# A change to a kernel

A Trainium2 kernel in Tile. Each change is traced through the code before it is run; then its result is given, and at the end why.

## The inputs

From the reference program:

~~~python
D_MODEL = 1024
BATCH = 1
SEQ = 1024
DEPTH = 2
DEC_BATCH = 8
DEC_SEQ = 8
PAST_LEN = 8192
PAGE_SIZE = 128
N_EVEN = (DEPTH + 1) // 2
N_ODD = DEPTH // 2
POOL_WINDOWS = (2, 4, 8, 16)
N_POOL_GROUPS = len(POOL_WINDOWS)
D_POOL = D_MODEL // 2
POOL_GROUP = D_POOL // N_POOL_GROUPS
POOL_BUF = max(POOL_WINDOWS) - 1
D_CONF = D_MODEL // 2
CONF_WIDTH = 31
D_GCONV = D_MODEL
GCONV_WIDTH = 3
D_FF = 2816
FFN_CONV_WIDTH = 3
N_MEM = 256
N_MEM_HEADS = 4
MEM_HEAD_DIM = D_MODEL // N_MEM_HEADS
RMS_EPS = 1e-6
LN_EPS = 1e-5
NORM_MIX_PRE, NORM_MIX_POST, NORM_X_PRE, NORM_X_POST, NORM_FFN_PRE, NORM_FFN_POST, NORM_MEM = range(7)
N_NORMS = 7
kernel_name = 'hybrid_pool_conformer_shortconv_decoder_step'
~~~

The reference program's inputs, by name, type and shape:

~~~text
x_prompt: float32 [1, 1024, 1024]
x_sample: float32 [8, 8, 1024]
state_pool: float32 [1, 8, 15, 512]
state_conf: float32 [1, 8, 30, 512]
state_gconv: float32 [1, 8, 2, 1024]
state_ffn: float32 [2, 8, 2, 2816]
cache_mem_k: float32 [2, 8, 256, 4, 256]
cache_mem_v: float32 [2, 8, 256, 4, 256]
mem_prompt: float32 [1, 256, 1024]
norm_gains: float32 [2, 7, 1024]
w_in_even: float32 [1, 1024, 1536]
w_pool: float32 [1, 4, 128, 128]
pool_scale: float32 [1, 512]
conf_w: float32 [1, 31, 512]
conf_b: float32 [1, 512]
conf_ln_g: float32 [1, 512]
conf_ln_b: float32 [1, 512]
w_out_even: float32 [1, 1024, 1024]
w_in_odd: float32 [1, 1024, 3072]
gconv_w: float32 [1, 3, 1024]
w_out_odd: float32 [1, 1024, 1024]
w_mem_q: float32 [2, 1024, 1024]
w_mem_k: float32 [2, 1024, 1024]
w_mem_v: float32 [2, 1024, 1024]
w_mem_o: float32 [2, 1024, 1024]
w_ffn_gate: float32 [2, 1024, 2816]
w_ffn_up: float32 [2, 1024, 2816]
ffn_conv_w: float32 [2, 3, 2816]
ffn_conv_b: float32 [2, 2816]
w_ffn_down: float32 [2, 2816, 1024]
~~~

## The kernel

This version passes the check below. Parts that the changes do not touch are left out, as marked.

~~~python
import concourse.bass as bass
import concourse.tile as tile
from concourse import mybir
F32 = mybir.dt.float32
F32R = mybir.dt.float32r
I32 = mybir.dt.int32
AF = mybir.ActivationFunctionType
ALU = mybir.AluOpType
AX = mybir.AxisListType
P = 128
D = 1024
KC = 8
NP = 512
NS = 64
# ... lines 15 to 22 left out
NM = 256
# ... lines 24 to 40 left out
class Half:
    def __init__(self, i):
        self.i = i
        self.n = NP if i == 0 else N2
        if i == 0:
            self.banks = [(0, NP)]
        else:
            self.banks = [(0, HB), (HB, HB)]
# ... lines 49 to 58 left out
class Times:
# ... lines 60 to 62 left out
    def __init__(self):
# ... lines 64 to 68 left out
        self.held = {"vector": [], "gpsimd": []}
# ... lines 70 to 89 left out
    def start(self, engine, outs, ins):
# ... lines 91 to 93 left out
        for a in outs:
# ... lines 95 to 98 left out
    def port(self, engine, t, ns):
        for a, b in self.held["gpsimd" if engine == "vector" else "vector"][-100:]:
            if a <= t < b:
                t = b
        self.held[engine].append((t, t + ns))
        return t
    def run(self, engine, ns, outs, ins, port=False):
        t = self.start(engine, outs, ins)
# ... lines 107 to 117 left out
        for a in outs:
            self.note(a, t, engine)
class Engine:
# ... lines 121 to 156 left out
    def __getattr__(self, op):
        f = getattr(self.eng, op)
        def call(*args, **kw):
            aps = [a for a in args if hasattr(a, "tensor")]
            outs = [kw["out"]] if "out" in kw else [aps.pop(0)]
            if "accum_out" in kw:
                outs.append(kw["accum_out"])
# ... lines 164 to 166 left out
            self.times.run(self.name, self.cost(op, outs[0], ins, kw), outs, ins,
# ... lines 168 to 177 left out
        self.name, self.live, self.freed, self.times = name, tk.live, tk.freed, tk.times
        self.live[name] = self.live.get(name, 0) + 1
# ... lines 180 to 189 left out
        self.slots = [None] * 4
# ... lines 191 to 202 left out
        self.slots = [None] * 4
class Ops:
    def __init__(self, tk, n, name, made=KC):
        self.tk, self.n, self.name, self.made, self.started = tk, n, name, made, False
        self.slots = [None] * KC
# ... lines 208 to 211 left out
    def clear(self):
        self.slots = [None] * KC
# ... lines 214 to 222 left out
class Trunk:
    def __init__(self, tc, t, pools):
        self.tc, self.t = tc, t
        self.times = Times()
        self.live, self.freed = {}, []
# ... lines 228 to 231 left out
        self.order, self.raw, self.ready = [], [], []
        self.n_load = self.n_split = self.n_used = 0
# ... lines 234 to 239 left out
    def slack(self, engine, most=None):
        while self.times.free[engine] - self.now > (BACKLOG if most is None else most):
            yield "step"
    def after(self, *aps):
        while self.now < max(self.times.ready(a) for a in aps) + MARGIN:
            yield "step"
    def pipe(self, n, stages, cond=None, src=None):
        done = [0] * len(stages)
        times = [[0.0] * n for _ in stages]
        while done[-1] < n:
# ... lines 250 to 263 left out
                some = True
            yield None if some else "step"
    def s(self, shape, dt, name):
        if self.count() >= NSLOT["s"]:
            raise RuntimeError("slots: %s for %s" % ({k: n for k, n in self.live.items() if n}, name))
        return Slot(self, shape, dt, name)
    def count(self):
        return sum(self.live.values())
    def room(self, n):
        return self.count() + n + max(2, sum(th.reserve + th.keep for th in self.threads)) <= NSLOT["s"]
    def tt(self, n=594, name="t"):
        return self.times.tile(self.T.tile([P, n], F32, tag="t", name=name), "t", NSLOT["t"])
    def bank(self, shape=(P, 512), name="b"):
        return self.times.tile(self.B.tile(list(shape), F32, tag="b", name=name, bufs=BANKS), "b", BANKS)
    def const(self, name, i, n=1):
        off = CONST_COLS[name][0]
        return self.cst[:, off + i:off + i + n]
    def gain(self, l, g, c):
        return self.const("gain", (l * 7 + g) * 8 + c)
    def load_to(self, i):
        while self.n_load < min(i, len(self.order)):
            w = self.times.tile(self.W.tile([P, 1024], F32, tag="w", name="wraw"), "w", NSLOT["w"])
            self.nc.sync.dma_start(w, self.t["w"][_INDEX[self.order[self.n_load]]])
            self.raw.append(w)
            self.n_load += 1
    def split_to(self, i):
        nc = self.nc
        while self.n_split < min(i, len(self.order)):
            self.load_to(self.n_split + 1)
            w = self.raw.pop(0)
            if self.order[self.n_split][0] in WHOLE:
                self.ready.append(w)
                self.n_split += 1
                continue
            hi = self.times.tile(self.W.tile([P, 1024], F32R, tag="w", name="whi"), "w", NSLOT["w"])
            nc.scalar.activation(out=hi, in_=w, func=AF.Copy)
            unit = self.order[self.n_split]
            self.n_split += 1
            if unit in self.kept:
                self.ready.append([hi, unit])
                continue
            lo = self.times.tile(self.W.tile([P, 1024], F32R, tag="w", name="wlo"), "w", NSLOT["w"])
            nc.vector.tensor_tensor(out=lo, in0=w, in1=hi.bitcast(F32), op=ALU.subtract)
            self.ready.append([hi, lo])
            if unit[0] in KEPT:
                self.kept[unit] = self.DR.tile([P, 1024], F32, name="lo_%s_%d" % unit)
                nc.gpsimd.dma_start(self.kept[unit], lo.bitcast(F32))
    def take(self, unit):
        nc = self.nc
        assert self.order[self.n_used] == unit
        self.n_used += 1
        self.split_to(self.n_used)
        while (self.n_split < self.n_used - 1 + MUST and self.raw
               and self.times.ready(self.raw[0]) <= self.now + SPLIT_BACKLOG):
            self.split_to(self.n_split + 1)
        self.load_to(self.n_used - 1 + AHEAD[0] + AHEAD[1])
        for w in self.ready[:LOW_AHEAD]:
            if isinstance(w, list) and isinstance(w[1], tuple):
                lo = self.times.tile(self.W.tile([P, 1024], F32R, tag="w", name="wlo"), "w", NSLOT["w"])
                nc.sync.dma_start(lo.bitcast(F32), self.kept[w[1]])
                w[1] = lo
        return self.ready.pop(0)
    def background(self):
        some = False
        for rank in range(3):
            if rank == 1:
                some = self.background_splits() or some
            for th, gen in [(x, g) for x in self.turn for g in x.bg if self.rank.get(g, 0) == rank]:
                while True:
                    try:
                        r = next(gen)
                    except StopIteration:
                        th.bg.remove(gen)
                        break
                    if r == "step":
                        break
                    some = True
        return some
    def background_splits(self):
        some = False
        free = self.times.free
        while (self.raw and self.n_split < self.n_used + AHEAD[0] and self.times.ready(self.raw[0]) <= self.now
               and max(free["vector"], free["scalar"]) - self.now <= SPLIT_BACKLOG):
            self.split_to(self.n_split + 1)
            some = True
        return some
    def can_run(self, th):
        w = th.want
        if w is None:
            return True
        if w == "bg":
            return not th.bg
        if w[0] == "wait":
            return w[1]()
        if w[0] == "slots":
            return self.count() + w[1] + sum(x.keep for x in self.threads) <= NSLOT["s"]
        raise ValueError(w)
    def schedule(self, script):
        idle = 0
        for i, th in enumerate(script):
            self.turn = sorted(self.threads, key=lambda x: script.index(x, i) if x in script[i:] else len(script))
            phase = th.phase
            while th.phase == phase:
                if self.can_run(th):
                    th.want = next(th.gen)
                    if th.want == "phase":
                        th.want = None
                        th.phase += 1
                    elif th.want == "pe":
                        th.want = None
                    else:
                        continue
                    self.background()
                    idle = 0
                else:
                    idle = 0 if self.background() else idle + 1
                    self.idle(100)
                    if idle > 2000:
                        raise RuntimeError(
                            "stuck: %s, %s" % ([(x.name, x.phase, x.want, len(x.bg)) for x in self.threads],
                                               {k: n for k, n in self.live.items() if n}))
    def mm3(self, out, w, x, start, stop):
        nc = self.nc
        nc.tensor.matmul(out, lhsT=w[0], rhs=x[0], start=start, stop=False)
        nc.tensor.matmul(out, lhsT=w[0], rhs=x[1], start=False, stop=False)
        nc.tensor.matmul(out, lhsT=w[1], rhs=x[0], start=False, stop=stop)
    @staticmethod
    def wk(w, k):
        return w[0][:, k * P:(k + 1) * P], w[1][:, k * P:(k + 1) * P]
    def proj(self, w, xs, H):
        out = []
        for o, n in H.banks:
            b = self.bank()
            for k in range(KC):
                if xs.made <= k:
                    self.wait_made(xs, k)
                x = xs[k]
                self.mm3(b[:, :n], self.wk(w, k), (x[:, 0, o:o + n], x[:, 1, o:o + n]), k == 0, k == KC - 1)
                if k in MID:
# ... lines 403 to 408 stand in the diff
            if xs.made > k:
                return
            self.idle(100)
        raise RuntimeError("stuck at a chunk")
    def started(self, xs):
        if xs.made >= READY and self.count() + KC - xs.made <= NSLOT["s"]:
            xs.started = True
        return xs.started
    def split(self, dst, src):
        nc = self.nc
        nc.scalar.activation(out=dst[:, 0], in_=src, func=AF.Copy)
        nc.vector.tensor_tensor(out=dst[:, 1], in0=src, in1=dst[:, 0].bitcast(F32), op=ALU.subtract)
    def rstd_gen(self, acc, n, out, dim, eps):
        nc = self.nc
        offs = []
        o = 0
        while o < n:
            offs.append((o, min(P, n - o)))
            o += P
        nt = len(offs)
        yield from self.after(acc)
        ps = self.bank(name="psum_s")
        for j, (o, m) in enumerate(offs):
            o = o + m - P
            nc.tensor.matmul(ps[:, j:j + 1], lhsT=acc[:, o:o + P], rhs=self.ones[:, 0:1])
        r = self.rsqrt(ps[:, :nt], nt, dim, eps)
        yield from self.after(r)
        for o, m in self.spans(n):
            pb = self.bank(name="psum_r") if out is not None else self.norm_bank()
            for i in range(o // P, -(-(o + m) // P)):
                w = min(P, o + m - i * P)
                nc.tensor.matmul(pb[:, i * P - o:i * P - o + w], lhsT=r[:, i:i + 1].to_broadcast([P, P]),
                                 rhs=self.ident[:, P - w:], start=True, stop=True)
            if out is not None:
                nc.scalar.activation(out=out[:, o:o + m], in_=pb[:, :m], func=AF.Copy)
        yield
        return (pb if out is None else out)[:, :n]
    def norm_bank(self):
        return self.times.tile(self.B.tile([P, 512], F32, tag="n", name="psum_n"), "n", 1)
    def rs(self, n):
        return self.tt(name="rs") if n > 512 else None
    @staticmethod
    def spans(n):
        return [(o, min(512, n - o)) for o in range(0, n, 512)]
# ... lines 453 to 468 left out
    def square_add(self, acc, src, n, c, before=None):
# ... lines 470 to 478 left out
    def prenorm_gen(self, H, l, g, ops, x, acc=None):
        nc, n = self.nc, H.n
        if acc is None:
            acc = self.tt(name="acc")[:, :n]
            yield from self.pipe(KC, self.squares(acc, x, n), src=lambda c: x[c])
        r = yield from self.rstd_gen(acc, n, self.rs(n), D, RMS_EPS)
        hs = {}
        def gained(c):
# ... lines 487 to 489 left out
            ops[c]
        def high(c):
            nc.scalar.activation(out=ops[c][:, 0], in_=hs[c], func=AF.Copy)
        def low(c):
            nc.vector.tensor_tensor(out=ops[c][:, 1], in0=hs.pop(c), in1=ops[c][:, 0].bitcast(F32), op=ALU.subtract)
            ops.made = c + 1
        yield from self.pipe(KC, [("vector", gained), ("scalar", high), ("vector", low)],
                             lambda: self.room(1) or ops.started and self.count() < NSLOT["s"])
# ... lines 498 to 508 left out
    def postnorm_gen(self, H, l, g, x, y, acc, y_out=None):
# ... lines 510 to 519 left out
                nc.sync.dma_start(y_out[:, c - 1:c + 1, :], x.pair(c // 2))
        stages = [("vector", gained), ("vector", add)]
        acc2 = None
        if y_out is None:
            acc2 = self.tt(name="acc")[:, :n]
            stages += self.squares(acc2, x, n)
        yield from self.pipe(KC, stages)
        y.clear()
        return acc2
    def chain_gen(self, H, l, g, y, acc, l2, g2, ops, src, dst, y_out=None):
        x = Chunks(self, H.n, "x")
        while not self.room(4):
            yield "step"
        self.load_x(x, src)
        acc2 = yield from self.postnorm_gen(H, l, g, x, y, acc, y_out)
        if y_out is None:
            for i in range(4):
                self.nc.sync.dma_start(dst[:, 2 * i:2 * i + 2, :], x.pair(i))
            yield from self.prenorm_gen(H, l2, g2, ops, x, acc2)
        x.clear()
    def load_x(self, x, src):
        for i in range(4):
            self.nc.sync.dma_start(x.pair(i), src[:, 2 * i:2 * i + 2, :])
    def out_proj(self, th, H, name, ops, y, acc):
        nc = self.nc
        added = None
        for c in range(KC):
            w = self.take((name, c))
            banks = self.proj(w, ops, H)
            yc = y[c]
            for b, (o, n) in zip(banks, H.banks):
                nc.scalar.activation(out=yc[:, o:o + n], in_=b[:, :n], func=AF.Copy)
            added = self.square_add(acc[:, :H.n], yc, H.n, c, added)
            yield "pe"
        added()
        ops.clear()
    def even_in(self, th, H, ops, cat):
        nc = self.nc
        us = [None] * 4
        cbs = [self.s([P, 2, H.n], F32, "cb") for _ in range(2)]
        ready = [0] * 4
        L = CW - 1
        th.bg.append(self.conv_gen(H, us, cbs, ready))
        self.rank[th.bg[-1]] = CONV_RANK + H.i
# ... lines 564 to 574 stand in the diff
            u = self.s([P, L + NP + NB * (L + 8) if H.i else L + NP], F32, "u")
            us_ = None
            if H.i == 0:
                nc.gpsimd.memset(u[:, 0:L], 0.0)
            else:
                nc.gpsimd.tensor_copy(out=u[:, 0:L], in_=self.carry_u[:, c, :])
                us_ = u[:, L + NP:].rearrange("p (b t) -> p b t", t=L + 8)
                nc.sync.dma_start(us_[:, :, 0:L], self.t["st_conf"][:, c])
            for bi, bo, n, to, kind in H.pieces:
                dst, like = u[:, L + to:L + to + n], lambda a: a
                if kind == "s":
                    dst, like = us_[:, :, L:], lambda a: a.rearrange("p (b t) -> p b t", t=8)
                nc.vector.tensor_tensor(out=dst, in0=like(b1[bi][:, bo:bo + n]), in1=like(sg[:, to:to + n]),
                                        op=ALU.mult)
            b1 = b2 = None
            if H.i == 0:
                nc.gpsimd.tensor_copy(out=self.carry_u[:, c, :], in_=u[:, NP:NP + L])
            else:
                nc.gpsimd.dma_start(self.t["o_conf_p"][:, c], u[:, NP:NP + L])
                nc.gpsimd.dma_start(self.t["o_conf_s"][:, c], us_[:, :, 8:])
            us[c] = (u, u[:, :L + NP], us_)
            del u
            yield "phase"
        pls = []
        for g in range(4):
            yield ("slots", 1)
            w = self.take(("in_even", g))
            b1 = self.proj(w, ops, H)
            pls.append(self.s([P, 2, H.n], F32R, "pl"))
            self.pool_chunk(th, H, g, b1, pls)
            yield "pe"
        ops.clear()
        yield "phase"
        yield "bg"
        if H.i == 0:
            self.wpool = self.s([P, 2, 4, P], F32R, "wpool")
            self.split(self.wpool.t, self.wp)
        for g in range(4):
            yield ("slots", 1)
            sc = self.const("pool_scale", g)
            x, c = pls[g], cat[g]
            for o, n in H.banks:
                b = self.bank()
                self.mm3(b[:, :n], (self.wpool[:, 0, g, :], self.wpool[:, 1, g, :]),
# ... lines 619 to 626 left out
    def pool_chunk(self, th, H, g, banks, pls):
# ... lines 628 to 630 left out
        bufs = [self.tt(name="sa")[:, :PB + NP]]
# ... lines 632 to 641 left out
        for bi, bo, n, to, kind in H.pieces:
            src = banks[bi][:, bo:bo + n]
# ... lines 644 to 654 left out
        outs = [pd[:, :NP]] if H.i == 0 else [pd[:, :NP], pd[:, NP:N2].rearrange("p (b t) -> p b t", t=8)]
        for (e, bufs), out, n in zip(parts, outs, (PB + NP, PB + 8)):
            src, d, i = e, 1, 0
            while d < w:
# ... lines 659 to 677 left out
    def conv_gen(self, H, us, cbs, ready):
        left, gens = list(CONV_ORDER), []
        while left or gens:
            while left and len(gens) < 2 and us[left[0]] is not None and self.times.ready(us[left[0]][1]) <= self.now:
# ... lines 682 to 688 left out
            for g in list(gens):
                if next(g, "end") == "end":
                    gens.remove(g)
            yield
    def conv_chunk(self, H, c, uv, cb, ready):
        nc = self.nc
        _, u, us_ = uv
# ... lines 696 to 708 left out
    def ln_gen(self, H, cbs, ready, cat):
# ... lines 710 to 712 left out
        while len(seen) < 4:
# ... lines 714 to 724 left out
        for o, m in H.banks:
            b = self.bank(name="mu")
            nc.tensor.matmul(b[:, :m], lhsT=self.ones, rhs=acc[:, o:o + m])
            mus.append(b)
        def centre(c):
            for b, (o, m) in zip(mus, H.banks):
# ... lines 731 to 742 left out
                                    op=ALU.subtract)
        yield from self.pipe(4, [("vector", scale), ("scalar", silu), ("vector", low)], lambda: self.room(1))
        cbs.clear()
    def taps(self, ext, cv, n, ws, bias=None):
        nc = self.nc
        if bias is None:
            nc.scalar.activation(out=cv[:, :n], in_=ext[:, 0:n], func=AF.Copy, scale=ws[0])
        else:
            nc.scalar.activation(out=cv[:, :n], in_=ext[:, 0:n], func=AF.Identity, scale=ws[0], bias=bias)
        for j in (1, 2):
            nc.vector.scalar_tensor_tensor(out=cv[:, :n], in0=ext[:, j:j + n], scalar=ws[j], in1=cv[:, :n],
                                           op0=ALU.mult, op1=ALU.add)
    def ext_prefix(self, H, ext, carry, c, st):
        nc = self.nc
        if H.i == 0:
            nc.gpsimd.memset(ext[:, 0:2], 0.0)
        else:
            nc.gpsimd.tensor_copy(out=ext[:, 0:2], in_=carry[:, c, :])
            nc.gpsimd.tensor_copy(out=ext[:, 514:594].rearrange("p (b t) -> p b t", t=10)[:, :, 0:2],
                                  in_=st[:, c, :].rearrange("p (b t) -> p b t", t=2))
    def ext_states(self, H, ext, carry, c, outc):
        nc = self.nc
        if H.i == 0:
            nc.gpsimd.tensor_copy(out=carry[:, c, :], in_=ext[:, NP:NP + 2])
        else:
            nc.gpsimd.tensor_copy(out=outc[:, c, 0:2], in_=ext[:, NP:NP + 2])
            nc.gpsimd.tensor_copy(out=outc[:, c, 2:18].rearrange("p (b t) -> p b t", t=2),
                                  in_=ext[:, 514:594].rearrange("p (b t) -> p b t", t=10)[:, :, 8:])
    def ext_views(self, H, ext, sh):
        out = []
        for bi, bo, n, to, kind in H.pieces:
            if kind == "p":
                out.append((bi, slice(bo, bo + n), slice(to, to + n), ext[:, sh + to:sh + to + n], lambda a: a))
            else:
                v = ext[:, 514:594].rearrange("p (b t) -> p b t", t=10)[:, :, sh:sh + 8]
                out.append((bi, slice(bo, bo + n), slice(to, to + n), v,
                            lambda a: a.rearrange("p (b t) -> p b t", t=8)))
        return out
    def odd_in(self, th, H, ops, yv):
        nc = self.nc
        ne = NP if H.i == 0 else 592
        st = outc = None
        if H.i == 1:
            st = self.times.tile(self.T.tile([P, 8, 16], F32, tag="t", name="st_g"), "t", NSLOT["t"])
            nc.sync.dma_start(st, self.t["st_gconv"])
# ... lines 788 to 801 stand in the diff
                nc.vector.tensor_tensor(out=v, in0=like(bc[bi][:, bs]), in1=like(xs[:, ts]), op=ALU.mult)
            self.ext_states(H, ext, self.carry_g, c, outc)
            cv = self.tt(name="cv")
            self.taps(ext, cv, ne, [self.const("gconv_w", c * 3 + j) for j in range(3)])
            yield "pe"
            yield ("slots", 1)
            w = self.take(("in_odd", 8 + c))
            bb = self.proj(w, ops, H)
            z = self.tt(name="z")[:, :H.n]
            for bi, bs, ts, v, like in self.ext_views(H, cv, 0):
                nc.vector.tensor_tensor(out=like(z[:, ts]), in0=like(bb[bi][:, bs]), in1=v, op=ALU.mult)
            self.split(yv[c], z)
            if c == 7:
                ops.clear()
                th.reserve = 0
                if H.i == 1:
                    nc.gpsimd.dma_start(self.t["o_gconv"], outc)
            yield "phase"
    def kv_thread(self, th):
        nc = self.nc
        mem = [self.s([P, 4, NM], F32, "mem") for _ in range(2)]
        for i in range(2):
            nc.sync.dma_start(mem[i].t, self.t["mem"][:, 4 * i:4 * i + 4, :])
            self.load_to(i + 1)
        todo, made, normed = [], [], []
        def chunk(c):
            return mem[c // 4][:, c % 4, :]
        def norm_gen():
            acc = self.tt(name="acc")[:, :NM]
            yield from self.pipe(KC, self.squares(acc, [chunk(c) for c in range(KC)], NM), src=chunk)
            rm = yield from self.rstd_gen(acc, NM, self.tt(name="rm"), D, RMS_EPS)
            def scaled(c):
                nc.vector.tensor_tensor(out=chunk(c), in0=chunk(c), in1=rm, op=ALU.mult)
                normed.append(c)
            yield from self.pipe(KC, [("vector", scaled)])
        def op_gen(l, ops):
            while len(normed) < KC:
                yield "step"
            def gained(c):
                nc.scalar.activation(out=ops[c], in_=chunk(c), func=AF.Copy, scale=self.gain(l, MEM, c))
                made.append(l)
            yield from self.pipe(KC, [("scalar", gained)], src=chunk)
        def out_gen():
            for l in range(2):
                for kind in "kv":
                    for c in range(KC):
                        while not todo:
# ... lines 849 to 866 left out
        for l in range(2):
            yield ("slots", 2)
            mop = [self.s([P, 4, NM], F32, "mop") for _ in range(2)]
            mops[l] = [mop[c // 4][:, c % 4] for c in range(KC)]
# ... lines 871 to 874 left out
            yield ("wait", lambda: l in made)
            for kind in "kv":
                for c in range(KC):
                    yield ("wait", lambda: len(todo) < 4)
                    w = self.take(("%s%d" % (kind, l), c))
                    b = self.bank()
                    for k in range(KC):
                        yield ("wait", lambda: made.count(l) > k)
                        nc.tensor.matmul(b[:, :NM], lhsT=w[:, k * P:(k + 1) * P], rhs=mops[l][k], start=k == 0,
                                         stop=k == KC - 1)
# ... lines 885 to 888 left out
                    if kind == "v" and c == KC - 1:
                        del mop, mops[l]
                    yield "phase" if c % 2 else "pe"
    def turn_v(self, l, h, v):
        nc = self.nc
        b = self.bank((P, 2, DH))
# ... lines 895 to 901 left out
    def load_head(self, l, h, values):
        nc = self.nc
        raw = self.tt(name="kvraw")[:, :2 * NM].rearrange("p (c n) -> p c n", n=NM)
        if values:
            nc.sync.dma_start(raw, self.vd[l][:, :, h * DH:(h + 1) * DH].rearrange("k p d -> p k d"))
        else:
            nc.sync.dma_start(raw, self.kd[l][:, 2 * h:2 * h + 2, :])
        yield from self.after(raw)
        yield from self.free(1)
        o = self.s([P, 2, 2, NM], F32R, "kv")
        self.split(o, raw)
        yield from self.after(o.t)
        return o
    def softmax(self, bank, pr, nt, m=P):
# ... lines 916 to 918 left out
        nc.vector.tensor_reduce(out=mx[:, :nt], in_=bank, axis=AX.X, op=ALU.max, negate=True)
        nc.vector.tensor_scalar(out=mx[:, :nt], in0=mx[:, :nt], scalar1=sc, scalar2=None, op0=ALU.mult)
        sm = self.R.tile([P, 4], F32, tag="sm", name="sm")[:m]
        for j in range(nt):
            nc.scalar.activation(out=pr[:, j, :], in_=bank[:, j, :], func=AF.Exp, scale=sc, bias=mx[:, j:j + 1],
# ... lines 924 to 928 left out
    def free(self, n):
        while self.count() + n > NSLOT["s"]:
            yield "step"
    def scores_gen(self, l, q, done, pr):
        for h in range(NH):
            while done[0] <= h or len(pr) > 1:
                yield "step"
            yield from self.free(4)
            x = [self.s([P, 2, NP], F32R, "qx") for _ in range(2)]
            k = yield from self.load_head(l, h, False)
            yield from self.after(q[2 * h], q[2 * h + 1])
            for dc in range(2):
                yield from self.slack("scalar")
                yield from self.slack("vector")
                self.split(x[dc].t, q[2 * h + dc][:, :NP])
# ... lines 944 to 946 left out
            for half in range(2):
                yield from self.slack("vector")
                yield from self.slack("scalar")
                b = self.bank((P, 2, NM))
                for j in range(2):
                    t0 = (half * 2 + j) * P
                    for dc in range(2):
                        self.mm3(b[:, j, :], (x[dc][:, 0, t0:t0 + P], x[dc][:, 1, t0:t0 + P]),
                                 (k[:, 0, dc, :], k[:, 1, dc, :]), dc == 0, dc == 1)
# ... lines 956 to 959 left out
    def outputs_gen(self, l, pr, o):
        nc = self.nc
        for h in range(NH):
            while h not in pr:
# ... lines 964 to 969 left out
            pts = [self.s([P, 2, NP], F32R, "pt") for _ in range(2)]
            for kc in range(2):
                yield from self.slack("vector")
                b = self.bank()
# ... lines 974 to 976 left out
                yield
            p = pr[h] = None
            del pr[h]
            yield from self.after(pts[0].t, pts[1].t)
            for dc in range(2):
                yield from self.slack("scalar")
                b = self.bank()
                for kc in range(2):
                    self.mm3(b, (v[:, 0, kc, dc * P:(dc + 1) * P], v[:, 1, kc, dc * P:(dc + 1) * P]),
                             (pts[kc][:, 0, :], pts[kc][:, 1, :]), kc == 0, kc == 1)
                nc.scalar.activation(out=o[2 * h + dc][:, :NP], in_=b, func=AF.Copy)
                yield
            v = pts = None
    def attention_gen(self, th, l, H, q, done, out):
        nc = self.nc
        pr = {}
        parts = [[self.scores_gen(l, q, done, pr), self.outputs_gen(l, pr, q)]]
        if H.i:
            smp = Samples(self, l, q)
            parts.append([smp.loader(), smp.scores(), smp.outputs()])
        for gens in parts:
            while gens:
                some = False
                for g in list(gens):
                    try:
                        some = next(g) is None or some
                    except StopIteration:
                        gens.remove(g)
                        some = True
                if not some:
                    yield "step"
                else:
                    yield
        th.keep = 0
        def high(c):
            nc.scalar.activation(out=out[c][:, 0], in_=q[c], func=AF.Copy)
        def low(c):
            nc.vector.tensor_tensor(out=out[c][:, 1], in0=q[c], in1=out[c][:, 0].bitcast(F32), op=ALU.subtract)
        yield from self.pipe(KC, [("scalar", high), ("vector", low)], lambda: self.room(1), src=lambda c: q[c])
    def attend(self, th, H, l, ops, out):
        nc = self.nc
        q, done = Chunks(self, H.n, "q"), [0]
        th.keep = KEEP
        th.bg.append(self.attention_gen(th, l, H, q, done, out))
# ... lines 1021 to 1029 stand in the diff
                    yield "pe"
            done[0] = h + 1
            if h == NH - 1:
                ops.clear()
            yield "phase"
        yield "bg"
    def ffn(self, th, H, l, ops, ys, acc, last=None):
        nc = self.nc
        ne = NP if H.i == 0 else 592
        st = outc = None
        if H.i == 1:
            st = self.times.tile(self.T.tile([P, NF, 16], F32, tag="t", name="st_f"), "t", NSLOT["t"])
            nc.sync.dma_start(st, self.t["st_ffn"][l])
            outc = self.times.tile(self.T.tile([P, NF, 18], F32, tag="t", name="out_f"), "t", NSLOT["t"])
        zs = {}
        def down(f0):
            z = [zs.pop(f0), zs.pop(f0 + 1)]
            if f0 == NF - 2 and last is not None:
                ws = [self.take(("down%d" % l, f0 + i)) for i in range(2)]
                for o, n in H.banks:
                    added = None
                    for c in range(KC):
                        b = self.bank()
                        for i in range(2):
                            self.mm3(b[:, :n], self.wk(ws[c // 4], (c % 4) * 2 + i),
                                     (z[i][:, 0, o:o + n], z[i][:, 1, o:o + n]), i == 0, i == 1)
                        yc = ys[c][:, o:o + n]
                        nc.vector.tensor_tensor(out=yc, in0=yc, in1=b[:, :n], op=ALU.add)
                        added = self.square_add(acc[:, o:o + n], yc, n, c, added)
                        if c % 4 == 3:
                            yield "pe"
                    added()
                    th.bg.append(last(o, n))
                return
            added = None
            for c in range(KC):
                if c % 4 == 0:
                    w = self.take(("down%d" % l, f0 + c // 4))
                for o, n in H.banks:
                    b = self.bank()
                    for i in range(2):
                        self.mm3(b[:, :n], self.wk(w, (c % 4) * 2 + i), (z[i][:, 0, o:o + n], z[i][:, 1, o:o + n]),
                                 i == 0, i == 1)
                    if f0 == 0:
                        nc.scalar.activation(out=ys[c][:, o:o + n], in_=b[:, :n], func=AF.Copy)
                    else:
                        nc.vector.tensor_tensor(out=ys[c][:, o:o + n], in0=ys[c][:, o:o + n], in1=b[:, :n],
                                                op=ALU.add)
                if f0 == NF - 2:
                    added = self.square_add(acc[:, :H.n], ys[c], H.n, c, added)
                if c == 3:
                    yield "pe"
            if added:
                added()
# ... lines 1084 to 1091 stand in the diff
                nc.scalar.activation(out=v, in_=like(bg_[bi][:, bs]), func=AF.Copy)
            self.ext_states(H, ext, self.carry_f, f, outc)
            cv = self.tt(name="cv")
            self.taps(ext, cv, ne, [self.const("ffn_w", (l * NF + f) * 3 + j) for j in range(3)],
                      self.const("ffn_b", l * NF + f))
# ... lines 1097 to 1104 stand in the diff
            zs[f] = self.s([P, 2, H.n], F32R, "z")
            self.split(zs[f], z)
            yield "phase"
            if f % 2 == 0 and f > 0:
                if f == 2:
                    yield ("slots", 4)
                    ys.all()
                yield from down(f - 2)
                yield "phase"
        ops.clear()
        th.reserve = 0
        yield from down(NF - 2)
        if H.i == 1:
            nc.gpsimd.dma_start(self.t["o_ffn"][l], outc)
    def half_thread(self, th, H):
        def chunks(name):
            return Chunks(self, H.n, name)
        def ops(name):
            return Ops(self, H.n, name)
        xd = self.xd[H.i]
        h = Ops(self, H.n, "h", 0)
        x = chunks("x")
        yield ("slots", 4)
        self.load_x(x, self.t["x%d" % H.i])
        th.bg.append(self.prenorm_gen(H, 0, MIX_PRE, h, x))
        yield "phase"
        yield ("wait", lambda: self.started(h))
        x = None
        for l in range(2):
            cat = ops("cat")
            if l == 0:
                yield from self.even_in(th, H, h, cat)
            else:
                yield from self.odd_in(th, H, h, cat)
            yield ("slots", 4)
            y = chunks("y").all()
            acc = self.tt(name="acc")
            yield from self.out_proj(th, H, ("out_even", "out_odd")[l], cat, y, acc)
            h = Ops(self, H.n, "h", 0)
            th.bg.append(self.chain_gen(H, l, MIX_POST, y, acc, l, X_PRE, h,
                                        self.t["x%d" % H.i] if l == 0 else xd, xd))
            yield "phase"
            yield ("wait", lambda: self.started(h))
            o = ops("o")
# ... lines 1149 to 1173 left out
    def last_gen(self, H, y, acc, x, o, n, y_out):
# ... lines 1175 to 1189 left out
        yield from self.pipe(KC, [("vector", gained), ("vector", add)])
    def run(self):
# ... lines 1192 to 1216 left out
        for word in SCRIPT.split():
            n, _, times = word.partition("*")
            for _ in range(int(times or 1)):
# ... lines 1220 to 1223 left out
        while any(th.bg for th in self.threads):
            self.background()
# ... lines 1226 to 1230 left out
def layer_units(l):
    if l == 0:
        u = [[("in_even", o + c) for o in (4, 8)] for c in (0, 3, 2, 1)]
        u += [[("in_even", c) for c in range(4)], [("out_even", c) for c in range(8)]]
    else:
        u = [[("in_odd", o + c) for o in (0, 16, 8)] for c in range(8)]
# ... lines 1237 to 1240 left out
    for f in range(NF):
        u.append([("gate%d" % l, f), ("up%d" % l, f)])
# ... lines 1243 to 1249 left out
class Samples:
    def __init__(self, tk, l, o):
        self.tk, self.l, self.o = tk, l, o
        self.raw, self.parts, self.pr = {}, {}, {}
        self.order = [(kind, h, i) for h in range(NH) for kind in "kv" for i in range(4)]
    def blocks(self, name):
        tk = self.tk
        z = [tk.s([P, NB * (2 * ZS + 8)], F32R, name) for _ in range(2)]
# ... lines 1258 to 1269 left out
    def load(self, job):
# ... lines 1271 to 1273 left out
        self.raw[job] = t
    def cut(self, job):
        tk, nc = self.tk, self.tk.nc
        raw = self.raw.pop(job)
        hi, lo = (tk.s([P, 1024], F32R, "cache") for _ in range(2))
        nc.scalar.activation(out=hi.t, in_=raw.t, func=AF.Copy)
        nc.vector.tensor_tensor(out=lo.t, in0=raw.t, in1=hi.t.bitcast(F32), op=ALU.subtract)
        self.parts[job] = (hi, lo)
    def loader(self):
        tk = self.tk
        jobs, raw = list(self.order), []
        while jobs or raw:
            while jobs and len(raw) < CACHE_AHEAD and tk.count() + 3 + len(raw) + (CACHE_ROOM if raw else 0) <= NSLOT["s"]:
                raw.append(jobs.pop(0))
                self.load(raw[-1])
            if (raw and len(self.parts) < CUT_AHEAD and tk.times.ready(self.raw[raw[0]].t) <= tk.now
# ... lines 1290 to 1292 left out
                self.cut(raw.pop(0))
# ... lines 1294 to 1296 left out
    def product(self, kind, h, zs, banks):
        tk = self.tk
        for i in range(4):
            while (kind, h, i) not in self.parts:
# ... lines 1301 to 1304 left out
            if not banks:
                banks.append(tk.bank())
            for j in range(2):
                o = (2 * i + j) * 2 * ZS
                for c in range(2):
                    x = slice((2 * j + c) * 256, (2 * j + c + 1) * 256)
                    for part in (hi.t, lo.t):
                        tk.nc.tensor.matmul(banks[0][:, :256], lhsT=zs[c][:, o:o + 2 * ZS], rhs=part[:, x],
# ... lines 1313 to 1321 left out
    def scores(self):
# ... lines 1323 to 1325 left out
        for h in range(NH):
            yield from tk.slack("vector")
            for dc in range(2):
                self.fill(qz[dc], self.o[2 * h + dc][:, NP:])
            banks = []
            yield from self.product("k", h, qz, banks)
            sc = tk.tt(name="ssc")[:NS, :NM]
            self.rows(banks[0], sc)
# ... lines 1334 to 1339 left out
    def outputs(self):
# ... lines 1341 to 1343 left out
        for h in range(NH):
            while h not in self.pr:
                yield "step"
            yield from tk.after(self.pr[h], ptz[0].t, ptz[1].t)
            b = [tk.bank() for _ in range(2)]
# ... lines 1349 to 1354 left out
            banks = []
            yield from self.product("v", h, ptz, banks)
            so = tk.tt(name="so")
            self.rows(banks[0], so[:NS, :DH])
            yield from tk.after(so)
            for dc in range(2):
                b = tk.bank()
                nc.tensor.transpose(b[:, :NS], so[:NS, dc * P:(dc + 1) * P], tk.ident[:NS, :NS])
                nc.scalar.activation(out=self.o[2 * h + dc][:, NP:], in_=b[:, :NS], func=AF.Copy)
# ... lines 1364 to 1366 left out
AHEAD = (3, 2)
# ... lines 1368 to 1371 left out
MUST = 3
# ... lines 1373 to 1375 left out
KEPT = ("in_even", "out_even", "q0", "o0")
# ... lines 1377 to 1383 left out
def _units():
    u = [("in_even", c) for c in range(12)] + [("out_even", c) for c in range(8)]
    u += [("in_odd", c) for c in range(24)] + [("out_odd", c) for c in range(8)]
    for l in range(2):
        u += [("%s%d" % (n, l), c) for n in "qokv" for c in range(8)]
        u += [("%s%d" % (n, l), c) for n in ("gate", "up", "down") for c in range(NF)]
    return u
_INDEX = {u: i for i, u in enumerate(_units())}
N_UNITS = len(_INDEX)
IN_SHAPES = {
    "w": (N_UNITS, P, 1024), "wpool": (P, 4, P), "consts": (P, N_CONST),
    "x0": (P, KC, NP), "x1": (P, KC, N2), "mem": (P, KC, NM),
# ... lines 1396 to 1398 left out
OUT_SHAPES = {
    "y0": (P, KC, NP), "y1": (P, KC, N2),
    "o_pool_p": (P, 4, PB), "o_pool_s": (P, 4, NB, PB), "o_conf_p": (P, 4, CW - 1), "o_conf_s": (P, 4, NB, CW - 1),
    "o_gconv": (P, 8, 18), "o_ffn": (2, P, NF, 18), "o_memk": (2, P, KC, NM), "o_memv": (2, 2, P, D),
}
def build(tc, t):
    from contextlib import ExitStack
    with ExitStack() as ctx:
# ... lines 1407 to 1413 left out
        with tc.manual_schedule():
            k = Trunk(tc, t, (S, T, W, B, C, R))
            k.DR = DR
            k.kd = [DR.tile([P, KC, NM], F32, name="kd%d" % l) for l in range(2)]
            k.vd = [DR.tile([2, P, D], F32, name="vd%d" % l) for l in range(2)]
            k.xd = [DR.tile([P, KC, h.n], F32, name="xd%d" % h.i) for h in k.halves]
            k.run()
NSLOT = {"s": 30, "t": 11, "w": 10}
def lay_out(inp):
    import numpy as np
    i = {k: np.asarray(v) for k, v in inp.items()}
    def units(w):
# ... lines 1426 to 1429 left out
    src = {"in_even": units(i["w_in_even"][0]), "out_even": units(i["w_out_even"][0]),
           "in_odd": units(i["w_in_odd"][0]), "out_odd": units(i["w_out_odd"][0])}
    for l in range(2):
        src["q%d" % l] = units(i["w_mem_q"][l])
        src["o%d" % l] = units(i["w_mem_o"][l])
        src["k%d" % l] = units(i["w_mem_k"][l])
        src["v%d" % l] = units(i["w_mem_v"][l])
        src["gate%d" % l] = units(i["w_ffn_gate"][l])
        src["up%d" % l] = units(i["w_ffn_up"][l])
# ... lines 1439 to 1444 left out
    xs = cm(i["x_sample"].reshape(NS, D))
    d = {"w": w, "wpool": i["w_pool"][0].transpose(1, 0, 2)}
    d["x0"] = xp[:, :, :NP]
    d["x1"] = np.concatenate([xp[:, :, NP:], xs], axis=2)
# ... lines 1449 to 1464 left out
    for g, wd in enumerate(WINDOWS):
# ... lines 1466 to 1478 left out
def lay_back(r):
# ... lines 1480 to 1498 left out
    outs = (y_p, y_s, pool_p, conf_p, gconv_p, ffn_p, mem_k, mem_v, pool_s, conf_s, gconv_s, ffn_s)
    return tuple(np.ascontiguousarray(o) for o in outs)
# ... lines 1501 to 1515 left out
~~~

## The check

Each version is built for the chip and then run in the instruction-level simulator with its race detector on. The run must end, and the outputs must be finite and agree with the reference within bounds. A version can fail by a data race, a semaphore race, a deadlock, NaN or inf, wrong values, a read of memory that it has not written, or a refusal by the build. The simulator fills memory that was never written with NaN and refuses most reads of bytes that still belong to an earlier tile. Tile gives a tile its slot at its first write; tiles of one tag take their slots in the order in which the code first writes them, while other ready work may be reordered; a deadlock over slots is found when the kernel is built. The race detector takes semaphore waits and drains, with what follows from them, as order. Queue order serves between TensorE's matmuls and transposes, except in the row-tile case below; on another engine it does not order a compute instruction's write after an earlier compute instruction's read, whatever the distance. It also counts as data races, when nothing orders them, two engines on one PSUM bank and 32-partition quadrant, reads included; two matmuls from different row tiles of one tiling mode into one bank and quadrant; and two Pool instructions in which different Q7 cores both read or both write the same 16 partitions, the cores being counted from each operand's start partition. A wait on an engine's compute instruction covers its earlier compute instructions. Most reads of SBUF or PSUM bytes last written under another tensor's name are refused, padding included.

## Change 1, to the kernel above

~~~diff
--- before.py
+++ after.py
@@ -403,6 +403,22 @@
                     self.background()
             out.append(b)
         return out
+    def proj_two(self, units, xs, H):
+        if xs.made == KC:
+            for u in units:
+                yield self.proj(self.take(u), xs, H)
+            return
+        ws = [self.take(u) for u in units]
+        outs = [[self.bank() for _ in H.banks] for _ in units]
+        for k in range(KC):
+            if xs.made <= k:
+                self.wait_made(xs, k)
+            x = xs[k]
+            for w, banks in zip(ws, outs):
+                for b, (o, n) in zip(banks, H.banks):
+                    self.mm3(b[:, :n], self.wk(w, k), (x[:, 0, o:o + n], x[:, 1, o:o + n]), k == 0, k == KC - 1)
+                self.background()
+        yield from outs
     def wait_made(self, xs, k):
         for _ in range(1000):
             self.background()
@@ -564,11 +580,10 @@
         th.bg.append(self.ln_gen(H, cbs, ready, cat))
         for c in (0, 3, 2, 1):
             yield ("slots", 1)
-            w = self.take(("in_even", 4 + c))
-            b1 = self.proj(w, ops, H)
+            two = self.proj_two([("in_even", 4 + c), ("in_even", 8 + c)], ops, H)
+            b1 = next(two)
             yield "pe"
-            w = self.take(("in_even", 8 + c))
-            b2 = self.proj(w, ops, H)
+            b2 = next(two)
             sg = self.tt(name="sg")
             for b, (o, n) in zip(b2, H.banks):
                 nc.scalar.activation(out=sg[:, o:o + n], in_=b[:, :n], func=AF.Sigmoid)
@@ -788,14 +803,13 @@
             outc = self.times.tile(self.T.tile([P, 8, 18], F32, tag="t", name="out_g"), "t", NSLOT["t"])
         for c in range(8):
             th.reserve = 9 - c
-            w = self.take(("in_odd", c))
-            bx = self.proj(w, ops, H)
+            two = self.proj_two([("in_odd", c), ("in_odd", 16 + c)], ops, H)
+            bx = next(two)
             xs = self.tt(name="xin")
             for b, (o, n) in zip(bx, H.banks):
                 nc.scalar.activation(out=xs[:, o:o + n], in_=b[:, :n], func=AF.Copy)
             yield "pe"
-            w = self.take(("in_odd", 16 + c))
-            bc = self.proj(w, ops, H)
+            bc = next(two)
             ext = self.tt(name="ext")
             self.ext_prefix(H, ext, self.carry_g, c, st)
             for bi, bs, ts, v, like in self.ext_views(H, ext, 2):
@@ -1021,9 +1035,9 @@
         self.rank[th.bg[-1]] = ATT_RANK
         for h in range(NH):
             yield ("slots", 1)
+            two = self.proj_two([("q%d" % l, 2 * h + dc) for dc in range(2)], ops, H)
             for dc in range(2):
-                w = self.take(("q%d" % l, 2 * h + dc))
-                banks = self.proj(w, ops, H)
+                banks = next(two)
                 for b, (o, n) in zip(banks, H.banks):
                     nc.scalar.activation(out=q[2 * h + dc][:, o:o + n], in_=b[:, :n], func=AF.Copy)
                 if dc == 0:
@@ -1084,8 +1098,8 @@
             yield "pe"
         for f in range(NF):
             th.reserve = max(0, 4 - len(zs)) + (4 if f < 3 else 0)
-            w = self.take(("gate%d" % l, f))
-            bg_ = self.proj(w, ops, H)
+            two = self.proj_two([("gate%d" % l, f), ("up%d" % l, f)], ops, H)
+            bg_ = next(two)
             ext = self.tt(name="ext")
             self.ext_prefix(H, ext, self.carry_f, f, st)
             for bi, bs, ts, v, like in self.ext_views(H, ext, 2):
@@ -1097,8 +1111,7 @@
             nc.scalar.activation(out=cv[:, :ne], in_=cv[:, :ne], func=AF.Silu)
             yield "pe"
             yield ("slots", 1)
-            w = self.take(("up%d" % l, f))
-            bu = self.proj(w, ops, H)
+            bu = next(two)
             z = self.tt(name="z")[:, :H.n]
             for bi, bs, ts, v, like in self.ext_views(H, cv, 0):
                 nc.vector.tensor_tensor(out=like(z[:, ts]), in0=like(bu[bi][:, bs]), in1=v, op=ALU.mult)
~~~

### Trace

1. The hunks in order.
- Hunk 1 adds `proj_two`. If `xs.made == KC` it does the old thing lazily. Otherwise it takes two units, makes two sets of banks (tag "b") and interleaves the two units' matmuls over k. Touches tag "w" (`NSLOT["w"]` is 10), PSUM banks, and the queue counters `n_used`, `n_split`, `n_load`.
- Hunk 2, `even_in`: units 4+c and 8+c go through one generator.
- Hunk 3, `odd_in`: units c and 16+c.
- Hunk 4, `attend`: the two q units of a head.
- Hunks 5 and 6, `ffn`: gate f and up f.

No tensor shape changes and no semaphore is written by hand.

2. Is the order of units kept? `take` has `assert self.order[self.n_used] == unit`. `layer_units` lists `(4, 8)` for each c in (0, 3, 2, 1), `(0, 16, 8)` for odd layers, and `("gate%d" % l, f), ("up%d" % l, f)`. Each new pair is adjacent and in that order. Between the two old takes there was only `yield "pe"`, or also `yield ("slots", 1)`, and `schedule` stays on one thread until "phase". `background` calls no `take`. The assertion holds. The lines for q in `layer_units` are left out; the old code took dc 0 and then dc 1, as the new code does.

3. Does the generator give the right objects? `next(two)` on the lazy path returns `self.proj(...)`, a list of banks. On the other path `yield from outs` gives `outs[0]`, then `outs[1]`, also lists of banks, one per entry of `H.banks`. `zip(b2, H.banks)` and `bg_[bi]` index them as before. Exactly two `next` calls are made for two yields, so no StopIteration arises.

4. Arithmetic of the second path. For each unit and bank the k loop issues `mm3(..., k == 0, k == KC - 1)`. Start falls on the first of three matmuls at k=0 and stop on the last at k=7. Interleaved groups could clear each other's written bits if they shared a bank, as the Trainium skill's PSUM page says of a second `first_mm` in one bank and quadrant. Each group here has its own `self.bank()`, a (128, 512) F32 tile of 2 KiB, which is one whole bank. The groups do not clear each other, and the sums are right.

5. PSUM count. Half 0 holds 2 banks, half 1 holds 4. In `even_in` and `odd_in` the first product's banks were already held while the second was computed, since b1 is read after b2. New is that both are open while `wait_made` runs background work. BANKS is in a left-out line; the "n" tag takes one of the 8 banks. The printed background users, such as `rstd_gen` and `outputs_gen`, evacuate their banks of tag "b" themselves. Whether the rest suffices cannot be formed; left open.

6. Slots of tag "s". The suspended frame keeps `x = xs[7]` alive. Rebinding `two` in the next trip drops it, and `ops.clear()` comes only after later trips. On those trips `made` is KC, so the frame holds no chunk. Nothing follows from this.

7. Tag "w" in the old code. Let u be the unit being used, with all units split into hi and lo. After `take(u)`, `n_used` = u+1. `load_to(self.n_used - 1 + AHEAD[0] + AHEAD[1])` with AHEAD (3, 2) loads units up to u+4. `background_splits` goes on while `n_split < n_used + AHEAD[0]`, so it splits up to u+3. The fullest moment is the split of u+3:
- u, u+1, u+2 as hi and lo: 6
- raw u+3 and raw u+4: 2
- hi and lo of u+3: 2

The total is 10, exactly `NSLOT["w"]`. The passing code can hold one unit under use with its whole lookahead and nothing more.

8. Tag "w" in the new code on the second path. `ws = [self.take(u) for u in units]` runs both takes before any matmul that reads u.
- Before the takes, with time to spare, u to u+2 are split and raw u+3 is loaded.
- `take(u)` loads u+4.
- `take(u+1)`: `n_used` = u+2. The MUST loop runs while `n_split < u+4`, so u+3 is split if its raw is ready: 6 + 2 + 2 = 10 slots. Then raw u+3 is free.
- `load_to(u+6)` loads u+5. Held now: u to u+3 as pairs, 8, and raws u+4 and u+5: 10.

All ten slots are taken, and u and u+1 cannot be given back before their matmuls at k=7.

9. Can anything ask for an eleventh slot in that state? `background_splits` now allows `n_split < n_used + AHEAD[0]` = u+5, so u+4 may be split. It asks only for `self.raw`, `times.ready(self.raw[0]) <= self.now` and a small vector and scalar backlog. No printed condition counts "w" slots. `proj_two` calls `self.background()` after each unit at every k, 16 times, and `wait_made` calls it up to 1000 times with `self.idle(100)` between. The load of u+4 is a [128, 1024] F32 tile, 512 KiB. By the Trainium skill's DMA page that is about 2 us fixed plus about 1.2 us, so it becomes ready inside the wait or inside these 48 matmuls per bank set. The split of u+4 is then emitted: `hi` is tile eleven.

10. Is waiting for a slot harmful, or only slow? `nc.scalar.activation(out=hi, ...)` stands in ScalarE's queue and needs a slot. Of the ten holders, raw u+4 is read by this activation and the following subtract. Raw u+5 and pairs u+2 and u+3 are read later still. So the first release can come only from u or u+1, after their k=7 matmuls. Those read `xs[7]`. When `xs.made <= 7`, chunk 7 is still to be made by `high`, `nc.scalar.activation(out=ops[c][:, 0], ...)`, emitted afterwards in the same ScalarE queue. The PSUM page calls that queue strict FIFO, and the kernel is under `manual_schedule`. The cycle is: ACT hi(u+4), then slot of u, then PE matmul k=7, then `xs[7]`, then ACT high(7), which stands behind hi(u+4). It closes.

11. Could the condition miss? If the split of u+4 is emitted only after high(7), ACT waits for PE and nothing cycles. But the second path is entered only with `made < KC`, and in `wait_made`, as between the matmuls of the k loop, modelled time passes and splits are tried. READY and SPLIT_BACKLOG are left out. Units in `self.kept` hold one slot before `LOW_AHEAD`, which eases some half-1 calls of `even_in` and `q0`. `in_odd`, `q1`, gate and up are not in KEPT and give full pairs. Thread interleaving could put kept units or one-slot WHOLE units among the lookahead of some calls, but the path has several entries over two halves and two layers, and one full set suffices.

12. Remaining places. The later trips, with `made == KC`, take units one at a time, so step 7's count holds again. Operands, engines and indices are those of `proj`. No new read of unwritten bytes appears, since `wait_made` precedes `xs[k]`.

13. Weighing. Values, unit order and bank groups hold. The bank total is open but less pressing. The "w" tag was exactly full with one unit in use, and now two are held while the lookahead grows by one: ten slots held and an eleventh wanted, ahead of the ScalarE work that would free one. It is not certain on every timing, but a first-trip call with late chunks very probably meets it. The forecast is a slot deadlock found when the kernel is built.

Verdict before the run: it deadlocks (chance of passing: 22 in 100).

### Result

The version deadlocked.

~~~text
DeadlockException: Deadlock detected!
Tile whi_243 (needed by I-244, InstActivation from kernel.py::165) is waiting for a slot of tag 'w' of pool 'w' (bufs=10); all of that tag's slots are held by whi_178, whi_192, whi_198, whi_204, wlo_180, wlo_194, wlo_200, wlo_206, wraw_190, wraw_210.
If the tiles on a line above must be live at the same time, raise bufs= for their tag or give some of them another tag.
  line 1525, in kernel: with tile.TileContext(nc) as tc:
~~~

## Trying a fix

Steps 8 to 10 found it: `whi_243` is the eleventh tile of tag 'w', the four whi/wlo pairs are u to u+3, and `wraw_190` and `wraw_210` are u+4 and u+5. Both limits on loads and splits must subtract the second unit held.

~~~diff
--- before.py
+++ after.py
@@ -231,5 +231,5 @@
         self.halves = [Half(0), Half(1)]
         self.order, self.raw, self.ready = [], [], []
-        self.n_load = self.n_split = self.n_used = 0
+        self.n_load = self.n_split = self.n_used = self.two_held = 0
         self.kept = {}
     @property
@@ -317,5 +317,5 @@
                and self.times.ready(self.raw[0]) <= self.now + SPLIT_BACKLOG):
             self.split_to(self.n_split + 1)
-        self.load_to(self.n_used - 1 + AHEAD[0] + AHEAD[1])
+        self.load_to(self.n_used - 1 - self.two_held + AHEAD[0] + AHEAD[1])
         for w in self.ready[:LOW_AHEAD]:
             if isinstance(w, list) and isinstance(w[1], tuple):
@@ -343,5 +343,5 @@
         some = False
         free = self.times.free
-        while (self.raw and self.n_split < self.n_used + AHEAD[0] and self.times.ready(self.raw[0]) <= self.now
+        while (self.raw and self.n_split < self.n_used - self.two_held + AHEAD[0] and self.times.ready(self.raw[0]) <= self.now
                and max(free["vector"], free["scalar"]) - self.now <= SPLIT_BACKLOG):
             self.split_to(self.n_split + 1)
@@ -409,4 +409,5 @@
                 yield self.proj(self.take(u), xs, H)
             return
+        self.two_held = 1
         ws = [self.take(u) for u in units]
         outs = [[self.bank() for _ in H.banks] for _ in units]
@@ -419,4 +420,5 @@
                     self.mm3(b[:, :n], self.wk(w, k), (x[:, 0, o:o + n], x[:, 1, o:o + n]), k == 0, k == KC - 1)
                 self.background()
+        self.two_held = 0
         yield from outs
     def wait_made(self, xs, k):
~~~

While both units are held, loads stop at u+4 and splits at u+3, so the fullest moment is 6 + 2 + 2 = 10 slots. The flag drops only after the k=7 matmuls are emitted. The remaining risk is PSUM: half 1 now keeps four banks open during background work in `attend`, `odd_in` and `ffn`, and BANKS is unprinted. `even_in` already held four, so a pass is likely. Chance of passing: 82 in 100.

The patched version passed the check.

The run confirms that ten slots suffice in the simulator's build and that the banks which its calls open fit there. Whether a call of half 1 took the two-unit path, with four banks, rests on READY, which is left out. The patched version was not run on a chip. The third bound, the MUST loop in `take`, still counts from `n_used`, but in the second `take` it too ends at the split of u+3. The patch cures the fault for the check. It gives up one unit of load and split lookahead while two are held, and the flag already lowers the load bound in the first `take`, before two are held. No single hunk was tested alone.

## Why change 1 failed

The rule is the code's own: no printed condition counts "w" slots, so only the lookahead bounds keep the sum at ten. Those bounds are counted from `n_used` and take it that one unit is in use. Before the change that was so in the places which the diff edits, because each unit's matmuls were all emitted before the next `take`. The exception is the last `down` of `ffn` when `last` is given: it takes two units before the matmuls of either. The splits that make its `z` operands are emitted before those takes, so it does not wait there for chunks still to be emitted; how much lookahead the queue has there is not printed. The ScalarE or VectorE leg that closes the cycle is likely, since the message names only the waiting write and the holders.

On a chip. The build stops while the instructions are being ordered, so no program exists and nothing reaches a chip.

The trace in hindsight. Steps 8 and 9 decided it, and both hold on what matters. Two steps are false in part, and neither changes the verdict. Step 5 says that `odd_in` already held the first product's banks while the second was computed, but the old `odd_in` copies `bx` into `xs` before it takes the second unit; of the two, only `even_in` reads its first banks after the second product. Step 11 says that nothing cycles once the split of u+4 comes after `high` for chunk 7, but `made` is set in `low`, and `split_to` emits the subtract for `lo` right after `hi`. A split emitted between that `high` and that `low` puts the subtract ahead of `low` in VectorE's queue, and the cycle closes there.

Step 7's count holds for one unit in use, but it passes over the last `down`, where the old code already takes two. Step 8's starting state, "u to u+2 are split", is only one case. The ids (`wraw_190` before `whi_192`) suggest that u+1 to u+3 were split in the second `take`, likely, with the same holders. Step 10's ScalarE leg is supported but not named by the message. Step 11 leaned on READY and SPLIT_BACKLOG, which are left out; the result settles that a call did enter this path with the split admitted. Step 5's open bank total is settled for the simulator: the patched version opens the same banks and passed.

To carry over. When a change holds more streamed units at once than before from a queue whose lookahead is counted from the units taken, recount the tag's slots at the fullest moment, background splits included, against `bufs`. Check whether the work that frees a slot stands behind the write that waits for one.
